# A change to a kernel

A Trainium2 kernel in Tile. Each change is traced through the code before it is run; then its result is given, and at the end why.

## The inputs

From the reference program:

~~~python
D_MODEL = 1024
BATCH = 1
SEQ = 512
DEPTH = 1
POOL_WIDTH = D_MODEL // 2
POOL_GROUPS = 4
POOL_GROUP_WIDTH = POOL_WIDTH // POOL_GROUPS
POOL_WINDOWS = (2, 4, 8, 16)
CONV_WIDTH = D_MODEL // 2
CONV_KERNEL = 31
N_BRANCHES = 2
IN_WIDTH = POOL_WIDTH + 2 * CONV_WIDTH + N_BRANCHES * D_MODEL
PEER_HEADS = 8
PEER_KEY_DIM = 256
PEER_HALF_DIM = PEER_KEY_DIM // 2
N_KEYS = 128
N_EXPERTS = N_KEYS * N_KEYS
PEER_TOPK_HALF = 16
PEER_TOPK = 16
PEER_CHUNK = 128
N_MOD = 6
EPS = 1e-6
kernel_name = "hybrid_pool_conformer_peer_adaln"
_drawn_inputs = setup_inputs
def setup_inputs(seed: int = 0) -> dict:
    key = jax.random.key(seed)
    ks = jax.random.split(key, 24)
    def nrm(k, shape, scale):
        return jax.random.normal(k, shape, jnp.float32) * scale
    def gain(k, shape):
        return 1.0 + 0.05 * jax.random.normal(k, shape, jnp.float32)
    L = DEPTH
    return {
        "x": nrm(ks[0], (BATCH, SEQ, D_MODEL), 1.0),
        "c": nrm(ks[1], (BATCH, D_MODEL), 1.0),
        "ada_w": nrm(ks[2], (L, D_MODEL, N_MOD * D_MODEL), 0.5 * D_MODEL ** -0.5),
        "ada_b": nrm(ks[3], (L, N_MOD * D_MODEL), 0.01),
        "norm1_g": gain(ks[4], (L, D_MODEL)),
        "w_in": nrm(ks[5], (L, D_MODEL, IN_WIDTH), D_MODEL ** -0.5),
        "b_in": nrm(ks[6], (L, IN_WIDTH), 0.01),
        "pool_w": nrm(ks[7], (L, POOL_GROUPS, POOL_GROUP_WIDTH, POOL_GROUP_WIDTH), POOL_GROUP_WIDTH ** -0.5),
        "pool_scale": gain(ks[8], (L, POOL_WIDTH)),
        "pool_up": nrm(ks[9], (L, POOL_WIDTH, D_MODEL), POOL_WIDTH ** -0.5),
        "dw_kernel": nrm(ks[10], (L, CONV_KERNEL, CONV_WIDTH), CONV_KERNEL ** -0.5),
        "dw_bias": nrm(ks[11], (L, CONV_WIDTH), 0.01),
        "conv_ln_g": gain(ks[12], (L, CONV_WIDTH)),
        "conv_ln_b": nrm(ks[13], (L, CONV_WIDTH), 0.01),
        "conv_out": nrm(ks[14], (L, CONV_WIDTH, D_MODEL), CONV_WIDTH ** -0.5),
        "w_out": nrm(ks[15], (L, D_MODEL, D_MODEL), D_MODEL ** -0.5),
        "norm2_g": gain(ks[16], (L, D_MODEL)),
        "w_query": nrm(ks[17], (L, D_MODEL, PEER_HEADS * PEER_KEY_DIM), D_MODEL ** -0.5),
        "sub_keys_1": nrm(ks[18], (L, N_KEYS, PEER_HALF_DIM), PEER_HALF_DIM ** -0.5),
        "sub_keys_2": nrm(ks[19], (L, N_KEYS, PEER_HALF_DIM), PEER_HALF_DIM ** -0.5),
        "expert_u": nrm(ks[20], (L, N_EXPERTS, D_MODEL), D_MODEL ** -0.5),
        "expert_v": nrm(ks[21], (L, N_EXPERTS, D_MODEL), PEER_HEADS ** -0.5),
        "final_g": gain(ks[22], (D_MODEL,)),
    }
def setup_inputs(seed=0):
    import zlib
    import numpy as np
    out = dict(_drawn_inputs(seed))
    spreads = {}
    factors = {'ada_b': 5.793,
     'norm1_g': 4.995,
     'b_in': 32.221,
     'pool_scale': 6.507,
     'dw_bias': 53.14,
     'conv_ln_g': 48.409,
     'conv_ln_b': 64.0,
     'norm2_g': 22.096}
    for name, (base, spread) in spreads.items():
        noise = np.random.default_rng([zlib.crc32(name.encode()), seed]).standard_normal(out[name].shape)
        drawn = base * np.exp(spread * noise) if base else spread * noise
        out[name] = __import__('jax').numpy.asarray(drawn.astype(out[name].dtype))
    for name, factor in factors.items():
        out[name] = (out[name] * factor).astype(out[name].dtype)
    return out
~~~

## The kernel

This version passes the check below.

~~~python
from contextlib import ExitStack
import concourse.bass as bass
import concourse.tile as tile
from concourse import mybir
from concourse.masks import make_identity
F32 = mybir.dt.float32
F16 = mybir.dt.float16
I32 = mybir.dt.int32
U32 = mybir.dt.uint32
AF = mybir.ActivationFunctionType
OP = mybir.AluOpType
AX = mybir.AxisListType
PSUM = bass.MemoryType.PSUM
P = 128
T = 512
D = 1024
NDC = D // P
NH = 8
TOPK = 16
HK = NH * TOPK
NB = 128
NA = T - NB
NTILE = 128
KCONV = 31
EPS = 1e-6
WS = 256.0
IWS = 1.0 / WS
VS = 64.0
GS = 4096.0
TG = 8
TST = 16
NS = 49
LAG, SPEND, DB, HOLD, VX = 2, 1.1, 3, 4, 1
LASTN = 3
XL = 124
GB = 3
SW = 0.8
SWE = 15
WSP = 0.25
ADAB = 3
FU = 3
BUD = 3.9
PL = ()
LNO = (1, 2, 3, 4, 5, 6, 7)
NPC = 8
UL = 6
BU, BV = 3.0, 1.0
STAIR = [TOPK // (a + 1) for a in range(TOPK)]
NCAND = sum(STAIR)
STARTS = [sum(STAIR[:a]) for a in range(TOPK)]
COLS = {}
_n = 0
for _name, _w in (("c", 8), ("ada_b", 48), ("norm1_g", 8), ("norm2_g", 8), ("b_in", 28),
                  ("pool_scale", 4), ("dw_bias", 4), ("conv_ln_g", 4), ("conv_ln_b", 4),
                  ("dw_kernel", 4 * KCONV)):
    COLS[_name] = (_n, _w)
    _n += _w
NCOLS = _n
def body(tc, xt, cols, c_row, ada_n, ada_t, win, pool_w, pup, cvo, wout, wq, keys, ut, un, vn, fg, out, dbg=None):
    nc = tc.nc
    V, A, G, PE, SP = nc.vector, nc.scalar, nc.gpsimd, nc.tensor, nc.sync
    es = ExitStack()
    const = es.enter_context(tc.tile_pool(name="const", bufs=1))
    stream = es.enter_context(tc.tile_pool(name="stream", bufs=1))
    dram = es.enter_context(tc.tile_pool(name="dram", bufs=1, space=bass.MemoryType.DRAM))
    ps_s = es.enter_context(tc.tile_pool(name="ps_s", bufs=2, space=PSUM))
    es.enter_context(tc.manual_schedule())
    def dump(name, ap):
        if dbg is not None and name in dbg:
            SP.dma_start(dbg[name], ap)
    def bc_row(ap, n):
        return bass.AP(tensor=ap.tensor, offset=ap.offset, ap=[[0, P], [1, n]])
    colt = const.tile([P, NCOLS], F32, name="colt")
    SP.dma_start(colt, cols)
    def col(name):
        o, w = COLS[name]
        return colt[:, o:o + w]
    ident = const.tile([P, P], F32, name="ident")
    make_identity(nc, ident)
    identh = const.tile([P, P], F16, name="identh")
    V.tensor_copy(identh, ident)
    ones_d = const.tile([P, P], F32, name="ones_d")
    V.memset(ones_d, 1.0 / D)
    ones_c = const.tile([P, P], F32, name="ones_c")
    V.memset(ones_c, 1.0 / 512)
    eps = const.tile([P, 1], F32, name="eps")
    V.memset(eps, EPS)
    warm = const.tile([P, 1], F32, name="warm")
    keyt = const.tile([P, 2, P], F32, name="keyt")
    h2hi = const.tile([P, NDC, T], F16, name="h2hi")
    h2lo = const.tile([P, NDC, T], F16, name="h2lo")
    h2b = const.tile([P, D], F32, name="h2b")
    gate2 = const.tile([P, D], F32, name="gate2")
    x1d = dram.tile([T // P, P, D], F32, name="x1d")
    wd = dram.tile([NA // TST, P, P, TST], F32, name="wd")
    def load_unit(src, bufs=4, pool=None):
        f = (pool or stream).tile([P, 1024], F32, name="unit_f", tag="f32", bufs=bufs)
        SP.dma_start(f, src)
        return f
    def high(f, scale, bufs=4, pool=None):
        hi = (pool or stream).tile([P, 1024], F16, name="unit_hi", tag="hi", bufs=bufs)
        A.activation(hi, f, AF.Copy, scale=scale)
        return hi
    def low(f, hi, scale, bufs=4, pool=None, eng=None):
        lo = (pool or stream).tile([P, 1024], F16, name="unit_lo", tag="lo", bufs=bufs)
        if eng is None:
            V.scalar_tensor_tensor(lo, f, scale, hi, op0=OP.mult, op1=OP.subtract)
        else:
            A.activation(f, f, AF.Copy, scale=scale)
            eng.tensor_tensor(lo, f, hi, op=OP.subtract)
        return hi, lo
    order = [8, 4, 9, 5, 0, 10, 6, 1, 11, 7, 2, 20, 21, 22, 3] + [23 + j for j in range(5)] + [12 + j for j in range(8)]
    units = [win[j] for j in order] + [pup[j] for j in range(4)] + [cvo[j] for j in range(4)]
    units += [wout[j] for j in range(8)] + [wq[j] for j in range(16)] + [ut[j] for j in range(NTILE)]
    loaded, highs, halves, used = {}, {}, {}, [0]
    def run_ahead(n, nl=4, nh=3, ns=2):
        for j in range(n, min(n + nl, len(units))):
            if j not in loaded:
                loaded[j] = load_unit(units[j])
        for j in range(n, min(n + nh, len(units))):
            if j not in highs:
                highs[j] = high(loaded[j], WS)
        for j in range(n, min(n + ns, len(units))):
            if j not in halves:
                halves[j] = low(loaded[j], highs[j], WS, eng=G if j in PL else None)
    def next_unit():
        n = used[0]
        used[0] += 1
        run_ahead(n)
        return halves.pop(n)
    def lows_ahead():
        run_ahead(used[0], nl=0, nh=0, ns=2)
    fill = []
    def spend(us, width=1):
        k = 0
        while us > 0 and fill:
            g = fill[k % min(width, len(fill))]
            try:
                us -= next(g)
                k += 1
            except StopIteration:
                fill.remove(g)
        return us
    def mm3(o, a, b, start, stop):
        PE.matmul(o, a[0], b[0], start=start, stop=False)
        PE.matmul(o, a[0], b[1], start=False, stop=False)
        PE.matmul(o, a[1], b[0], start=False, stop=stop)
    xs_ = ExitStack()
    xp = xs_.enter_context(tc.tile_pool(name="xp", bufs=1, side="right"))
    x_t = xp.tile([P, NDC, T], F32, name="x_t")
    fs = ExitStack()
    front = fs.enter_context(tc.tile_pool(name="front", bufs=1))
    pfs = ExitStack()
    psf = pfs.enter_context(tc.tile_pool(name="psf", bufs=1, space=PSUM))
    def ps():
        return psf.tile([P, 512], F32, name="mm", tag="mm", bufs=4)
    def dense(rhs, p=None):
        hi, lo = next_unit()
        p = ps()
        for k in range(NDC):
            s = slice(k * P, (k + 1) * P)
            mm3(p, (hi[:, s], lo[:, s]), (rhs[0][:, k], rhs[1][:, k]), k == 0, k == NDC - 1)
        return p
    crow = front.tile([P, D], F32, name="crow")
    cst = front.tile([P, NDC, 32], F32, name="cst")
    V.memset(cst, 0.0)
    A.activation(cst[:, :, 0], col("c"), AF.Silu)
    one = front.tile([P, 1], F32, name="one")
    V.memset(one, 1.0)
    mods = [const.tile([P, NDC], F32, name=f"mod{b}") for b in range(6)]
    sig = front.tile([P, 16, T], F32, name="sig")
    def load_ada(u):
        f = front.tile([P, D], F32, name="ada_f", tag="ada_f", bufs=ADAB)
        SP.dma_start(f, ada_t[u - 2 * NDC])
        return f
    def modulate(k, acol, scol, r, hi, lo):
        if k < NDC:
            V.scalar_tensor_tensor(sig[:, k], x_t[:, k], acol[:, k:k + 1], r, op0=OP.mult, op1=OP.mult)
            A.activation(hi[:, k], sig[:, k], AF.Identity, bias=scol[:, k:k + 1])
        if k:
            V.scalar_tensor_tensor(lo[:, k - 1], sig[:, k - 1], scol[:, k - 1:k], hi[:, k - 1],
                                   op0=OP.add, op1=OP.subtract)
    def first_units(n, psum, rhs, per_chunk, finish):
        outs = [psum() for _ in range(n)]
        n0 = used[0]
        used[0] += n
        for k in range(NDC + n):
            per_chunk(k)
            for j in range(n):
                c = k - 1 - j
                if 0 <= c < NDC:
                    hi, lo = halves[n0 + j]
                    s = slice(c * P, (c + 1) * P)
                    mm3(outs[j], (hi[:, s], lo[:, s]), (rhs[0][:, c], rhs[1][:, c]), c == 0, c == NDC - 1)
                    if c == NDC - 1:
                        halves[n0 + j] = None
                        finish(j, outs[j])
    yc = front.tile([P, 4, T], F32, name="yc")
    hhi = front.tile([P, NDC, T], F16, name="hhi")
    hlo = front.tile([P, NDC, T], F16, name="hlo")
    shift1, a1 = mods[0], mods[1]
    spare = [t.rearrange("p a b -> p (a b)").rearrange("p (k n) -> p k n", k=NDC)
             for t in (sig[:, 8:12], sig[:, 12:16], yc, h2hi.bitcast(F32), h2lo.bitcast(F32))]
    def start_load(u):
        SP.dma_start(spare[u % 5], ada_n[u].rearrange("p (k n) -> p k n", k=NDC))
    pn1 = psf.tile([P, 512], F32, name="ssq", tag="st", bufs=2)
    for k in range(0, NDC, 2):
        SP.dma_start(x_t[:, k:k + 2], xt[:, k:k + 2])
    run_ahead(0, nl=FU, nh=0, ns=0)
    for u in range(5):
        start_load(u)
    for k in range(NDC):
        sq = front.tile([P, 512], F32, name="sq", tag="rstd" if k == 0 else "sql", bufs=1 if k == 0 else 4)
        A.activation(sq, x_t[:, k], AF.Square)
        if k == 0:
            sq0 = sq
        elif k < NDC - 1:
            V.tensor_tensor(sq0, sq0, sq, op=OP.add)
    PE.matmul(pn1, ones_d, sq0, start=True, stop=False)
    PE.matmul(pn1, ones_d, sq, start=False, stop=True)
    run_ahead(0, nl=0, nh=FU, ns=FU)
    rstd = front.tile([P, 512], F32, name="rstd")
    A.activation(rstd, pn1, AF.Sqrt, bias=eps)
    b1 = front.tile([P, NDC], F32, name="b1")
    V.scalar_tensor_tensor(b1, col("ada_b")[:, 8:16], 1.0, col("norm1_g"), op0=OP.add, op1=OP.mult)
    pmod = psf.tile([P, 512], F32, name="pmod", tag="st", bufs=2)
    rows1 = {}
    def start_rows(q):
        p = ps_s.tile([P, 512], F32, name="s_ps", tag="s_ps", bufs=2)
        rows1[q] = front.tile([P, 512], F32, name="row", tag="df", bufs=2)
        for b in (1, 0):
            u = 2 * q + 1 - b
            for k in range(NDC):
                r = slice(32 * (k % 4), 32 * (k % 4) + 32)
                PE.matmul(p[r, b * 256:(b + 1) * 256], cst[:, k], spare[u % 5][:, k], start=(k < 4), stop=(k >= 4))
            if u + 5 < NDC:
                start_load(u + 5)
        A.activation(rows1[q], p, AF.Copy)
    def start_turn(q):
        row = rows1.pop(q)
        for c in range(4):
            b, k = c // 2, 2 * q + c % 2
            PE.matmul(pmod[:, b * NDC + k:b * NDC + k + 1], row[:, c * P:(c + 1) * P], one, start=True, stop=True)
        s = slice(2 * q, 2 * q + 2)
        V.tensor_tensor(shift1[:, s], pmod[:, s], col("ada_b")[:, s], op=OP.add)
        V.tensor_tensor(a1[:, s], pmod[:, NDC + 2 * q:NDC + 2 * q + 2], col("norm1_g")[:, s], op=OP.mult)
        V.tensor_tensor(a1[:, s], a1[:, s], b1[:, s], op=OP.add)
        for c in (2 * q, 2 * q + 1):
            V.scalar_tensor_tensor(sig[:, c], x_t[:, c], a1[:, c:c + 1], rstd, op0=OP.mult, op1=OP.mult)
            A.activation(hhi[:, c], sig[:, c], AF.Identity, bias=shift1[:, c:c + 1])
        for c in (2 * q, 2 * q + 1):
            V.scalar_tensor_tensor(hlo[:, c], sig[:, c], shift1[:, c:c + 1], hhi[:, c], op0=OP.add, op1=OP.subtract)
    bin_ = col("b_in")
    dwk = front.tile([P, 4 * KCONV], F32, name="dwk")
    V.tensor_scalar(dwk, col("dw_kernel"), IWS, None, op0=OP.mult)
    bws = front.tile([P, 4], F32, name="bws")
    V.tensor_scalar(bws, bin_[:, 4:8], WS, None, op0=OP.mult)
    PADC = KCONV - 1
    pw = front.tile([P, 4, P], F32, name="pw")
    rec = front.tile([P, 4, 16], F32, name="rec")
    for q in range(4):
        for i in range(16):
            G.memset(rec[:, q, i:i + 1], 1.0 / min(i + 1, 2 << q))
    mxhi = front.tile([P, 4, T], F16, name="mxhi")
    mxlo = front.tile([P, 4, T], F16, name="mxlo")
    ychi = front.tile([P, 4, T], F16, name="ychi")
    yclo = front.tile([P, 4, T], F16, name="yclo")
    def conv(q, g):
        y = ps_s.tile([P, 512], F32, name="s_ps", tag="s_ps", bufs=2)
        V.tensor_scalar(y, g[:, 0:T], dwk[:, q * KCONV:q * KCONV + 1], col("dw_bias")[:, q:q + 1],
                        op0=OP.mult, op1=OP.add)
        yield 0.6
        for i in range(1, KCONV):
            V.scalar_tensor_tensor(y, g[:, i:i + T], dwk[:, q * KCONV + i:q * KCONV + i + 1], y,
                                   op0=OP.mult, op1=OP.add)
            yield 0.68
        A.activation(yc[:, q], y, AF.Copy)
    def windows(q, p):
        pt = front.tile([P, 16 + T], F32, name="pt", bufs=2)
        G.memset(pt[:, :16], 0.0)
        A.activation(pt[:, 16:], p, AF.Identity, scale=IWS, bias=bin_[:, q:q + 1])
        cur, step = pt, 1
        while step < (2 << q):
            nx = front.tile([P, 16 + T], F32, name="win%d" % step, tag="pwa" if step in (1, 4) else "pwb", bufs=1)
            if 4 * step <= (2 << q):
                G.memset(nx[:, :16], 0.0)
            G.tensor_tensor(nx[:, 16:], cur[:, 16:], cur[:, 16 - step:16 - step + T], op=OP.add)
            cur, step = nx, 2 * step
        return cur, pt
    def pooled(q, cur, pt):
        df = front.tile([P, T], F32, name="df", tag="df", bufs=2)
        V.scalar_tensor_tensor(df, cur[:, 16:], 0.5 / (1 << q), pt[:, 16:], op0=OP.mult, op1=OP.subtract)
        V.tensor_tensor(df[:, :16], cur[:, 16:32], rec[:, q], op=OP.mult)
        V.tensor_tensor(df[:, :16], df[:, :16], pt[:, 16:32], op=OP.subtract)
        return df
    def pool_map(q, df):
        pm = ps()
        PE.matmul(pm, pw[:, q], df, start=True, stop=True)
        A.activation(mxhi[:, q], pm, AF.Copy, scale=col("pool_scale")[:, q:q + 1])
        V.scalar_tensor_tensor(mxlo[:, q], pm, col("pool_scale")[:, q:q + 1], mxhi[:, q],
                               op0=OP.mult, op1=OP.subtract)
    nada = [2 * NDC]
    adaf = []
    def ada_load():
        if nada[0] < 6 * NDC:
            adaf.append((nada[0], load_ada(nada[0])))
            nada[0] += 1
    def ada_step():
        if adaf:
            u, f = adaf.pop(0)
            b, j = divmod(u, NDC)
            G.tensor_tensor(f, f, crow, op=OP.mult)
            A.activation(f, f, AF.Copy, accum_out=mods[b][:, j:j + 1])
            if j == NDC - 1:
                G.tensor_tensor(mods[b], mods[b], col("ada_b")[:, b * 8:(b + 1) * 8], op=OP.add)
    lnorm = {}
    def ln_mean():
        lnorm["mu"] = psf.tile([P, 512], F32, name="mu", tag="st", bufs=2)
        ys = front.tile([P, 512], F32, name="ys", tag="sql", bufs=4)
        G.tensor_tensor(ys, yc[:, 0], yc[:, 1], op=OP.add)
        G.tensor_tensor(ys, ys, yc[:, 2], op=OP.add)
        lnorm["ys"] = ys
    def ln_mean2():
        PE.matmul(lnorm["mu"], ones_c, lnorm["ys"], start=True, stop=False)
        PE.matmul(lnorm["mu"], ones_c, yc[:, 3], start=False, stop=True)
    def ln_center():
        for q in range(4):
            V.tensor_tensor(yc[:, q], yc[:, q], lnorm["mu"], op=OP.subtract)
        lnorm["sq"] = []
        for q in range(4):
            sq = front.tile([P, 512], F32, name="sql", tag="sql", bufs=4)
            A.activation(sq, yc[:, q], AF.Square)
            lnorm["sq"].append(sq)
            if q in (1, 2):
                G.tensor_tensor(lnorm["sq"][0], lnorm["sq"][0], sq, op=OP.add)
    def ln_var():
        pv = psf.tile([P, 512], F32, name="var", tag="st", bufs=2)
        PE.matmul(pv, ones_c, lnorm["sq"][0], start=True, stop=False)
        PE.matmul(pv, ones_c, lnorm["sq"][3], start=False, stop=True)
        lnorm["r"] = front.tile([P, 512], F32, name="rstdc", tag="rstd")
        A.activation(lnorm["r"], pv, AF.Sqrt, bias=eps)
    def ln_scale():
        V.reciprocal(lnorm["r"], lnorm["r"])
        for q in range(4):
            V.tensor_tensor(yc[:, q], yc[:, q], lnorm["r"], op=OP.mult)
    def ln_silu():
        run_ahead(used[0], nl=3, nh=3, ns=2)
        for q in range(4):
            A.activation(yc[:, q], yc[:, q], AF.Silu, scale=col("conv_ln_g")[:, q:q + 1],
                         bias=col("conv_ln_b")[:, q:q + 1])
            A.activation(ychi[:, q], yc[:, q], AF.Copy)
    def ln_low():
        for q in range(4):
            V.tensor_tensor(yclo[:, q], yc[:, q], ychi[:, q], op=OP.subtract)
    LN = (ln_mean, ln_mean2, ln_center, ln_var, ln_scale, ln_silu, ln_low)
    at = {}
    def after(n, f, *a):
        at.setdefault(n, []).append((f, a))
    gated, wins, dfs = {}, {}, {}
    def do_df(q):
        dfs[q] = pooled(q, *wins[q])
    def do_map(q):
        pool_map(q, dfs[q])
    def unit_out(n, p):
        j = order[n]
        budget = BUD
        if 8 <= j < 12:
            sg = gated[j - 8] = front.tile([P, T], F32, name="sg", bufs=2)
            A.activation(sg, p, AF.Sigmoid, scale=IWS, bias=bin_[:, j:j + 1])
        elif 4 <= j < 8:
            g = front.tile([P, PADC + T], F32, name="glu", bufs=4)
            G.memset(g[:, :PADC], 0.0)
            V.scalar_tensor_tensor(g[:, PADC:], p, bws[:, j - 4:j - 3], gated[j - 4], op0=OP.add, op1=OP.mult)
            fill.append(conv(j - 4, g))
            budget -= 0.7
        elif j < 4:
            wins[j] = windows(j, p)
            after(n + 2, do_df, j)
            after(n + 4, do_map, j)
        else:
            A.activation(sig[:, j - 12], p, AF.Sigmoid, scale=IWS, bias=bin_[:, j:j + 1])
        if n >= FU:
            lows_ahead()
        for f, a in at.get(n, []):
            f(*a)
            budget -= 0.8
        ada_step()
        ada_load()
        spend(budget, 2)
        if not fill and n > 12 and "c" not in lnorm:
            lnorm["c"] = n
            for k, f in zip(LNO, LN):
                after(n + k, f)
    V.reciprocal(rstd, rstd)
    used[0] = FU
    outs = [ps() for _ in range(FU)]
    start_rows(0)
    start_turn(0)
    start_rows(1)
    run_ahead(FU, nl=2, nh=0, ns=0)
    SP.dma_start(crow, bc_row(c_row, D))
    SP.dma_start(pw, pool_w)
    SP.dma_start(keyt, keys)
    ada_load()
    for q in range(4):
        if q == 3:
            A.activation(crow, crow, AF.Silu)
            run_ahead(FU, nl=2, nh=1, ns=1)
        for j in range(FU):
            hi, lo = halves[j]
            for k in (2 * q, 2 * q + 1):
                s = slice(k * P, (k + 1) * P)
                mm3(outs[j], (hi[:, s], lo[:, s]), (hhi[:, k], hlo[:, k]), k == 0, k == NDC - 1)
            if j == 0 and q < 3:
                start_turn(q + 1)
            if j == FU - 1 and q < 2:
                start_rows(q + 2)
            if q == 3:
                del halves[j]
                unit_out(j, outs[j])
    dump("hhi", hhi)
    for n in range(FU, len(order)):
        unit_out(n, dense((hhi, hlo)))
    nu = len(order)
    if fill:
        spend(1e9, 2)
        for f in LN:
            f()
    dump("yc", yc)
    def half(rhs):
        hi, lo = next_unit()
        r = []
        for jj in range(2):
            p = ps()
            for k in range(4):
                s = slice(k * 256 + jj * P, k * 256 + (jj + 1) * P)
                mm3(p, (hi[:, s], lo[:, s]), (rhs[0][:, k], rhs[1][:, k]), k == 0, k == 3)
            r.append(p)
        return r
    for u in range(4):
        for jj, p in enumerate(half((mxhi, mxlo))):
            j = 2 * u + jj
            V.scalar_tensor_tensor(sig[:, j], p, IWS, sig[:, j], op0=OP.mult, op1=OP.mult)
        lows_ahead()
        for f, a in at.get(nu + u, []):
            f(*a)
        ada_step()
        ada_load()
    mghi, mglo = hhi, hlo
    mg_lows = []
    def mg_low(j, m):
        V.tensor_tensor(mglo[:, j], m, mghi[:, j], op=OP.subtract)
    for u in range(4):
        for jj, p in enumerate(half((ychi, yclo))):
            j = 2 * u + jj
            m = front.tile([P, T], F32, name="m", tag="sql", bufs=4)
            V.scalar_tensor_tensor(m, p, IWS, sig[:, 8 + j], op0=OP.mult, op1=OP.mult)
            G.tensor_tensor(m, m, sig[:, j], op=OP.add)
            A.activation(mghi[:, j], m, AF.Copy)
            mg_lows.append((j, m))
            if len(mg_lows) > 1:
                mg_low(*mg_lows.pop(0))
        lows_ahead()
        ada_step()
        ada_load()
    mg_low(*mg_lows.pop(0))
    while adaf or nada[0] < 6 * NDC:
        ada_step()
        ada_load()
    gate1, shift2, a2 = mods[2], mods[3], mods[4]
    V.tensor_scalar(gate1, gate1, IWS, None, op0=OP.mult)
    V.scalar_tensor_tensor(a2, a2, 1.0, col("norm2_g"), op0=OP.add, op1=OP.mult)
    pn2 = psf.tile([P, 512], F32, name="ssq2", tag="st", bufs=2)
    sqs = {}
    A.activation(warm, eps, AF.Sqrt)
    for j in range(NDC):
        p = dense((mghi, mglo))
        V.scalar_tensor_tensor(x_t[:, j], p, gate1[:, j:j + 1], x_t[:, j], op0=OP.mult, op1=OP.add)
        sqs[j] = front.tile([P, 512], F32, name="sq2", tag="sql", bufs=4) if j else yc[:, 0]
        A.activation(sqs[j], x_t[:, j], AF.Square)
        lows_ahead()
        if 0 < j < NDC - 1:
            G.tensor_tensor(sqs[0], sqs[0], sqs[j], op=OP.add)
    PE.matmul(pn2, ones_d, sqs[0], start=True, stop=False)
    PE.matmul(pn2, ones_d, sqs[NDC - 1], start=False, stop=True)
    dump("x1t", x_t)
    rstd2 = front.tile([P, 512], F32, name="rstd2", tag="rstd")
    A.activation(rstd2, pn2, AF.Sqrt, bias=eps)
    V.reciprocal(rstd2, rstd2)
    pfs.close()
    prs = ExitStack()
    psr = prs.enter_context(tc.tile_pool(name="psr", bufs=1, space=PSUM))
    def natural(src, dst, hf):
        p = psr.tile([P, 4, P], F32, name="nat", tag="w", bufs=3)
        for k in range(4):
            src(p[:, k], hf * 4 + k)
        A.activation(dst, p.rearrange("p a b -> p (a b)"), AF.Copy)
    def x1_piece(t, hf):
        xs = sig[:, 8 + 2 * t + hf] if t < 3 else xp.tile([P, 512], F32, name="xs", tag="xs", bufs=2)
        natural(lambda o, k: PE.transpose(o, x_t[:, k, t * P:(t + 1) * P], ident), xs, hf)
        SP.dma_start(x1d[t, :, hf * 512:(hf + 1) * 512], xs)
    pieces = [(x1_piece, (t, hf)) for t in range(4) for hf in range(2)]
    for f, a in pieces[:NPC]:
        f(*a)
    pieces = pieces[NPC:]
    n2 = used[0]
    def second_chunk(k):
        e = max(2, k - NDC + 2)
        run_ahead(n2, nl=min(k + 4, 6), nh=e + 1, ns=e)
        if k <= NDC:
            modulate(k, a2, shift2, rstd2, h2hi, h2lo)
    def q_tile():
        return psr.tile([P, 512], F32, name="q_ps", tag="q", bufs=2)
    firsts = {}
    first_units(2, q_tile, (h2hi, h2lo), second_chunk, firsts.__setitem__)
    fs.close()
    ring = es.enter_context(tc.tile_pool(name="ring", bufs=1, reuse_waits="tile"))
    bsel = es.enter_context(tc.tile_pool(name="bsel", bufs=1, reuse_waits="tile"))
    rs = ExitStack()
    sel = rs.enter_context(tc.tile_pool(name="sel", bufs=1, reuse_waits="tile"))
    S = {}
    cur = {}
    def u_steps(n):
        while n > 0:
            if not cur:
                cur.update(i=len(S), k=0, w=next_unit(), p=ps_s.tile([P, 512], F32, name="s_ps", tag="s_ps", bufs=2)[:, 0:NA])
            k = cur["k"]
            hi, lo = cur["w"]
            s = slice(k * P, (k + 1) * P)
            mm3(cur["p"], (hi[:, s], lo[:, s]), (h2hi[:, k, NB:], h2lo[:, k, NB:]), k == 0, k == NDC - 1)
            cur["k"] += 1
            n -= 1
            if cur["k"] == UL:
                lows_ahead()
            if cur["k"] == NDC:
                sg = ring.tile([P, NA], F32, name="s_sb", tag="s_sb", bufs=NS)
                A.activation(sg, cur["p"], AF.Gelu_apprx_tanh, scale=IWS)
                S[cur["i"]] = sg
                cur.clear()
    i16 = bsel.tile([P, TOPK, NH], F16, name="i16")
    for j in range(TOPK):
        G.memset(i16[:, j], float(j))
    i128 = sel.tile([P, P], F16, name="i128")
    G.iota(i128, pattern=[[1, P]], base=0, channel_multiplier=0, allow_small_or_imprecise_dtypes=True)
    vals, idxs = [[[(sel if t else bsel).tile([P, NH, TOPK], dt, name=f"{n}{t}{s}", tag=f"{n}{t}{s}") for s in range(2)]
                   for t in range(4)] for n, dt in (("v", F32), ("i", U32))]
    def h2_piece(hf):
        def src(o, k):
            PE.matmul(o, h2hi[:, k, 0:P], identh, start=True, stop=False)
            PE.matmul(o, h2lo[:, k, 0:P], identh, start=False, stop=True)
        natural(src, h2b[:, hf * 512:(hf + 1) * 512], hf)
    gbs = {}
    def gate_bc(hf):
        gbs[hf] = xp.tile([P, 4, P], F32, name="gb", tag="xs", bufs=2)
        for k in range(4):
            A.activation(gbs[hf][:, k], mods[5][:, hf * 4 + k:hf * 4 + k + 1].to_broadcast([P, P]), AF.Copy)
    def gate_piece(hf):
        def src(o, k):
            PE.matmul(o, gbs[hf][:, k % 4], ident, start=True, stop=True)
        natural(src, gate2[:, hf * 512:(hf + 1) * 512], hf)
    pieces += [(f, (hf,)) for f in (h2_piece, gate_bc, gate_piece) for hf in range(2)]
    def top16(ch, sc):
        hd, hf = divmod(ch, 2)
        vi = [(vals[t][hf], idxs[t][hf], wqp.tile([P, P], F32, name="s2", bufs=4)) for t in range(4)]
        for t, (v, ix, s2) in enumerate(vi):
            V.max(v[:, hd, 0:8], sc[:, t])
        for t, (v, ix, s2) in enumerate(vi):
            V.max_index(ix[:, hd, 0:8], v[:, hd, 0:8], sc[:, t])
        for t, (v, ix, s2) in enumerate(vi):
            V.match_replace(s2, v[:, hd, 0:8], sc[:, t], -3.0e38)
        for t, (v, ix, s2) in enumerate(vi):
            V.max(v[:, hd, 8:16], s2)
        for t, (v, ix, s2) in enumerate(vi):
            V.max_index(ix[:, hd, 8:16], v[:, hd, 8:16], s2)
    top = sel.tile([P, 4, NH, TOPK], F32, name="top")
    pos = sel.tile([P, 4, NH, TOPK], U32, name="pos")
    def select(h0, t, pool=None, top=top, pos=pos):
        pool = pool or sel
        v1, v2 = [v[:, h0:h0 + 4] for v in vals[t]]
        cand = pool.tile([P, 4, NCAND], F32, name="cand", bufs=2)
        def add(a0, na, nb, o0):
            o = cand[:, :, o0:o0 + na * nb].rearrange("p h (a b) -> p h a b", b=nb)
            V.tensor_tensor(o, v1[:, :, a0:a0 + na].unsqueeze(3).to_broadcast([P, 4, na, nb]),
                            v2[:, :, None, 0:nb].to_broadcast([P, 4, na, nb]), op=OP.add)
        for a in range(5):
            add(a, 1, STAIR[a], STARTS[a])
        add(5, 3, 2, STARTS[5])
        add(8, 8, 1, STARTS[8])
        yield 0.8
        hs = range(4)
        s2 = [pool.tile([P, NCAND], F32, name="c2", bufs=8) for h in hs]
        for h in hs:
            V.max(top[:, t, h0 + h, 0:8], cand[:, h])
        yield 0.5
        for h in hs:
            V.max_index(pos[:, t, h0 + h, 0:8], top[:, t, h0 + h, 0:8], cand[:, h])
        yield 0.5
        for h in hs:
            V.match_replace(s2[h], top[:, t, h0 + h, 0:8], cand[:, h], -3.0e38)
        yield 0.5
        for h in hs:
            V.max(top[:, t, h0 + h, 8:16], s2[h])
        yield 0.5
        for h in hs:
            V.max_index(pos[:, t, h0 + h, 8:16], top[:, t, h0 + h, 8:16], s2[h])
        yield 0.5
    wqs = ExitStack()
    wqp = wqs.enter_context(tc.tile_pool(name="wqp", bufs=1, reuse_waits="tile"))
    qs = {}
    for ch in range(17):
        if ch < 16:
            if ch < 2:
                p = firsts[ch]
            else:
                hi, lo = next_unit()
                p = q_tile()
                for k in range(NDC):
                    s = slice(k * P, (k + 1) * P)
                    mm3(p, (hi[:, s], lo[:, s]), (h2hi[:, k], h2lo[:, k]), k == 0, k == NDC - 1)
                lows_ahead()
                if ch == 15:
                    run_ahead(used[0], nl=4, nh=4, ns=3)
            qs[ch] = wqp.tile([P, 512], F32, name="qs", bufs=2)
            A.activation(qs[ch], p, AF.Copy, scale=IWS)
        if ch:
            p2 = psr.tile([P, 4, P], F32, name="sc_ps", tag="sc", bufs=1)
            for t in range(4):
                PE.matmul(p2[:, t], qs[ch - 1][:, t * P:(t + 1) * P], keyt[:, (ch - 1) % 2], start=True, stop=True)
            sc = wqp.tile([P, 4, P], F32, name="sc", bufs=3)
            A.activation(sc, p2, AF.Copy)
            top16(ch - 1, sc)
        if ch == 8:
            for t in range(1, 4):
                fill.append(select(0, t))
        if ch < SWE:
            spend(SW)
        if pieces:
            f, a = pieces.pop(0)
            f(*a)
    assert not pieces
    dump("h2b", h2b)
    wqs.close()
    xs_.close()
    aT = sel.tile([P, 2, NA, 2], F16, name="aT")
    gT = sel.tile([P, 2, NA, 2], F16, name="gT")
    gL = sel.tile([P, NA], F32, name="gL")
    ss_ = ExitStack()
    sel2 = ss_.enter_context(tc.tile_pool(name="sel2", bufs=1, side="right", reuse_waits="tile"))
    def tree_sum(x, n):
        while n > 1:
            h = n // 2
            V.tensor_tensor(x[:, 0:h], x[:, 0:h], x[:, n - h:n], op=OP.add)
            n = n - h
            yield 0.07 + n * HK / 1024 * 0.55
    late = []
    slot = 0
    ex = sel2.tile([P, 4, NH, TOPK], F32, name="ex")
    sm = sel2.tile([P, 4, NH], F32, name="sm")
    gt = sel2.tile([P, 4, HK], F32, name="gt")
    def softmax():
        tv = top[:, 1:].rearrange("p t h k -> p (t h) k")
        V.tensor_tensor(ex[:, 1:].rearrange("p t h k -> p (t h) k"), tv, tv[:, :, 0:1].to_broadcast([P, 3 * NH, TOPK]),
                        op=OP.subtract)
        late.append((exps, (), slot))
        yield 0.5
    def exps():
        A.activation(ex[:, 1:], ex[:, 1:], AF.Exp)
        fill.insert(0, gates())
    def gates():
        sv = sm[:, 1:].rearrange("p t h -> p (t h)")
        V.tensor_reduce(sv, ex[:, 1:].rearrange("p t h k -> p (t h) k"), axis=AX.X, op=OP.add)
        V.reciprocal(sv, sv)
        yield 0.8
        for t in range(1, 4):
            V.tensor_tensor(gt[:, t].rearrange("p (k h) -> p k h", h=NH), ex[:, t].rearrange("p h k -> p k h"),
                            sm[:, t, None, :].to_broadcast([P, TOPK, NH]), op=OP.mult)
            done.add(t)
            yield 0.2
    bs = {}
    def block0(pool):
        top = pool.tile([P, 1, NH, TOPK], F32, name="top0")
        pos = pool.tile([P, 1, NH, TOPK], U32, name="pos0")
        yield from select(0, 0, pool, top, pos)
        yield from select(4, 0, pool, top, pos)
        ex = pool.tile([P, NH, TOPK], F32, name="ex0")
        sv = pool.tile([P, NH], F32, name="sm0")
        V.tensor_tensor(ex, top[:, 0], top[:, 0, :, 0:1].to_broadcast([P, NH, TOPK]), op=OP.subtract)
        A.activation(ex, ex, AF.Exp)
        yield 0.2
        bs["bgate"] = bsel.tile([P, HK], F32, name="bgate", tag="v00")
        bs["pre"] = bsel.tile([P, HK], F32, name="pre", tag="v01")
        yield from decode(0, pool, pos)
        V.tensor_reduce(sv, ex, axis=AX.X, op=OP.add)
        V.reciprocal(sv, sv)
        V.tensor_tensor(bs["bgate"].rearrange("p (k h) -> p k h", h=NH), ex.rearrange("p h k -> p k h"),
                        sv[:, None, :].to_broadcast([P, TOPK, NH]), op=OP.mult)
    done = set()
    def decode(t, sel2, pos=pos):
        pf = sel2.tile([P, HK], F16, name="pf", bufs=2 if t else 1)
        V.tensor_copy(pf.rearrange("p (k h) -> p k h", h=NH), pos[:, t].rearrange("p h k -> p k h"))
        ge = sel2.tile([P, 15, HK], F16, name="ge", tag="ge", bufs=DB if t else 1)
        yield 0.2
        for j in range(15):
            V.tensor_scalar(ge[:, j], pf, float(STARTS[j + 1]), 64.0 + STAIR[j], op0=OP.is_ge, op1=OP.mult)
            if j % 5 == 4:
                yield 0.5
        yield from tree_sum(ge, 15)
        gi = sel2.tile([P, HK], I32, name="gi", bufs=2 if t else 1)
        ra = sel2.tile([P, 2, HK], F16, name="ra", bufs=2 if t else 1)
        V.tensor_copy(gi, ge[:, 0])
        yield 0.15
        V.tensor_single_scalar(gi, gi, 6, op=OP.arith_shift_right)
        yield 0.15
        V.tensor_copy(ra[:, 0], gi)
        yield 0.15
        V.scalar_tensor_tensor(pf, ra[:, 0], 64.0, pf, op0=OP.mult, op1=OP.add)
        yield 0.2
        V.tensor_tensor(ra[:, 1], pf, ge[:, 0], op=OP.subtract)
        yield 0.15
        it = sel2.tile([P, 2, HK], F16, name="it", bufs=3 if t else 1)
        for s in range(2):
            ixh = sel2.tile([P, TOPK, NH], F16, name="ixh", bufs=2 if t else 1)
            V.tensor_copy(ixh, idxs[t][s].rearrange("p h a -> p a h"))
            eq = sel2.tile([P, TOPK, HK], F16, name="eq", tag="ge", bufs=DB if t else 1)
            V.tensor_tensor(eq.rearrange("p a (k h) -> p a k h", h=NH),
                            ra[:, s].rearrange("p (k h) -> p k h", h=NH)[:, None].to_broadcast([P, TOPK, TOPK, NH]),
                            i16[:, :, None, :].to_broadcast([P, TOPK, TOPK, NH]), op=OP.is_equal)
            yield 1.3
            V.tensor_tensor(eq.rearrange("p a (k h) -> p a k h", h=NH),
                            eq.rearrange("p a (k h) -> p a k h", h=NH),
                            ixh[:, :, None, :].to_broadcast([P, TOPK, TOPK, NH]), op=OP.mult)
            yield 1.2
            yield from tree_sum(eq, TOPK)
            V.tensor_copy(it[:, s], eq[:, 0])
            yield 0.1
        if t == 0:
            ef = sel2.tile([P, HK], F32, name="ef", bufs=1)
            V.scalar_tensor_tensor(ef, it[:, 0], 128.0, it[:, 1], op0=OP.mult, op1=OP.add)
            bs["eidx"] = bsel.tile([P, HK], I32, name="eidx", tag="i00")
            V.tensor_copy(bs["eidx"], ef)
            return
        late.append((turn, (t, it), slot))
    def turn(t, it):
        c0 = (t - 1) * P
        assert t in done
        for s in range(2):
            pt_ = psr.tile([P, P], F16, name="tp", tag="q", bufs=2)
            PE.transpose(pt_, it[:, s], identh)
            A.activation(aT[:, s, c0:c0 + P], twice(pt_), AF.Copy)
        pt_ = psr.tile([P, P], F32, name="tpg", tag="sc", bufs=1)
        PE.transpose(pt_, gt[:, t], ident)
        A.activation(gT[:, 0, c0:c0 + P], twice(pt_), AF.Copy, scale=GS)
        V.scalar_tensor_tensor(gL[:, c0:c0 + P], pt_, GS, gT[:, 0, c0:c0 + P, 0], op0=OP.mult, op1=OP.subtract)
        A.activation(gT[:, 1, c0:c0 + P], twice(gL[:, c0:c0 + P]), AF.Copy)
    def twice(ap):
        return ap[:, :, None].to_broadcast([P, P, 2])
    def one_hots(g):
        t0 = g * TG
        o1, o2, oh, ol = [wpool.tile([P, TG, P], F16, name=n, bufs=2) for n in ("o1", "o2", "oh", "ol")]
        shape = [P, TG, P // 2, 2]
        def pairs(x):
            return x.rearrange("p t (i w) -> p t i w", w=2)
        def bc(ap):
            return ap[:, t0:t0 + TG, None, :].to_broadcast(shape)
        iota = i128.rearrange("p (i w) -> p i w", w=2)[:, None].to_broadcast(shape)
        V.tensor_tensor(pairs(o2), bc(aT[:, 1]), iota, op=OP.is_equal)
        V.tensor_tensor(pairs(o1), bc(aT[:, 0]), iota, op=OP.is_equal)
        V.tensor_tensor(pairs(oh), pairs(o2), bc(gT[:, 0]), op=OP.mult)
        V.tensor_tensor(pairs(ol), pairs(o2), bc(gT[:, 1]), op=OP.mult)
        return o1, oh, ol
    wst = [None]
    def w_build(g, o):
        o1, oh, ol = o
        t0 = g * TG
        if t0 % TST == 0:
            wst[0] = wpool.tile([P, P, TST], F32, name="wst", bufs=2)
        for q in range(TG // 4):
            p = psr.tile([P, 4, P], F32, name="w_ps", tag="w", bufs=3)
            for j in range(4):
                t = q * 4 + j
                PE.matmul(p[:, j], oh[:, t], o1[:, t], start=True, stop=False)
                PE.matmul(p[:, j], ol[:, t], o1[:, t], start=False, stop=True)
            c = t0 % TST + q * 4
            A.activation(wst[0][:, :, c:c + 4].rearrange("p i t -> p t i"), p, AF.Copy, scale=1.0 / GS)
        if (t0 + TG) % TST == 0:
            SP.dma_start(wd[t0 // TST], wst[0])
    def selection():
        for t in range(1, 4):
            yield from select(4, t)
        yield from softmax()
        fill.append(decodes(1, 3))
        fill.append(decodes(2))
    def decodes(*ts):
        for t in ts:
            yield from decode(t, sel2)
    fill.append(selection())
    slot = 0
    while fill or late:
        u_steps(4)
        slot += 1
        while late and late[0][2] + LAG <= slot:
            f, a, _ = late.pop(0)
            f(*a)
        if slot > 1:
            spend(SPEND, 2)
    ss_.close()
    ws_ = ExitStack()
    wpool = ws_.enter_context(tc.tile_pool(name="wpool", bufs=1, side="right", reuse_waits="tile"))
    NG = NA // TG
    hots = one_hots(0)
    owed = 0.0
    left = [max(0, (NS - HOLD - len(S)) * NDC)]
    for g in range(NG):
        nxt = one_hots(g + 1) if g + 1 < NG else None
        n = left[0] // (NG - g)
        left[0] -= n
        u_steps(n)
        w_build(g, hots)
        owed = spend(owed + WSP)
        hots = nxt
    assert not fill
    u_steps((NS - len(S)) * NDC - cur.get("k", 0))
    ws_.close()
    rs.close()
    prs.close()
    main = es.enter_context(tc.tile_pool(name="main", bufs=1, reuse_waits="tile"))
    psv = es.enter_context(tc.tile_pool(name="psv", bufs=1, space=PSUM))
    b0s = ExitStack()
    fill.append(block0(b0s.enter_context(tc.tile_pool(name="b0", bufs=1, side="right", reuse_waits="tile"))))
    bw = main.tile([P, HK], F32, name="bw")
    bacc = main.tile([P, D], F32, name="bacc")
    acc = [[psv.tile([P, 512], F32, name=f"acc{t}{h}") for h in range(2)] for t in range(NA // P)]
    W8 = 8
    NBUF = 4
    def gather(n):
        t = gp[0].tile([P, D], F32, name="gat", tag="gat", bufs=NBUF)
        k = n % HK
        G.indirect_dma_start(out=t, out_offset=None, in_=un if n < HK else vn,
                             in_offset=bass.IndirectOffsetOnAxis(ap=bs["eidx"][:, k:k + 1], axis=0))
        return t
    gat, gp = {}, []
    def gather_ahead(n):
        for m in range(n, min(n + NBUF, 2 * HK)):
            if m not in gat:
                gat[m] = gather(m)
    def b_step(n):
        gather_ahead(n)
        t = gat.pop(n)
        gat[n] = None
        if n < HK:
            V.scalar_tensor_tensor(t, t, 1.0, h2b, op0=OP.mult, op1=OP.mult, accum_out=bs["pre"][:, n:n + 1])
            return
        k = n - HK
        if k == 0:
            A.activation(bw, bs["pre"], AF.Gelu_apprx_tanh)
            V.tensor_tensor(bw, bw, bs["bgate"], op=OP.mult)
            V.tensor_scalar(bacc, t, bw[:, 0:1], None, op0=OP.mult)
        else:
            V.scalar_tensor_tensor(bacc, t, bw[:, k:k + 1], bacc, op0=OP.mult, op1=OP.add)
    vl, vs, gs, wr = {}, {}, {}, {}
    def v_ahead(i, nl, ns):
        own = len(S) < NTILE or i == 0
        if not own:
            nl, ns = nl + VX, ns + VX
        kw = dict(bufs=2, pool=main) if own else {}
        kh = dict(bufs=3, pool=main) if own else {}
        for j in range(i, min(i + nl, NTILE)):
            if j not in vl:
                vl[j] = load_unit(vn[j * P:(j + 1) * P, :], **kw)
        for j in range(i, min(i + ns, NTILE)):
            if j not in vs:
                vs[j] = low(vl[j], high(vl[j], VS, **kh), VS, **kh)
    def w_load(b):
        if b < NTILE // W8 and b not in wr:
            wr[b] = main.tile([P, NA // TST, W8, TST], F32, name="wr", bufs=2)
            SP.dma_start(wr[b].rearrange("p c i t -> p c (i t)"),
                         wd[:, :, b * W8:(b + 1) * W8, :].rearrange("c p i t -> p c (i t)"))
    def g_tile(i, between=None):
        if i >= NTILE:
            return
        g = main.tile([P, NA], F32, name="g", bufs=2)
        V.tensor_tensor(g.rearrange("p (c t) -> p c t", t=TST), S[i].rearrange("p (c t) -> p c t", t=TST),
                        wr[i // W8][:, :, i % W8, :], op=OP.mult)
        ghi = main.tile([P, NA], F16, name="ghi", bufs=GB)
        glo = main.tile([P, NA], F16, name="glo", bufs=GB)
        A.activation(ghi, g, AF.Copy)
        if between:
            between()
        V.tensor_tensor(glo, g, ghi, op=OP.subtract)
        gs[i] = ghi, glo
    hs = [slice(h * 512, (h + 1) * 512) for h in range(2)]
    rows = {}
    def rows_half(t, h):
        if h == 0:
            rows[t] = (gp[0].tile([P, D], F32, name="y", tag="gat", bufs=NBUF),
                       [main.tile([P, 512], F32, name="yfg", tag=g, bufs=3) for g in ("hi", "lo")],
                       main.tile([P, 2], F32, name="rsd", bufs=2))
        y, z, r = rows[t][0][:, hs[h]], rows[t][1][h], rows[t][2][:, h:h + 1]
        sq = ps_s.tile([P, 512], F32, name="ysq", tag="s_ps", bufs=2)
        E = V if t else G
        if t == 0:
            E.tensor_tensor(y, bacc[:, hs[h]], gate2[:, hs[h]], op=OP.mult)
        else:
            V.scalar_tensor_tensor(y, acc[t - 1][h], 1.0 / VS, gate2[:, hs[h]], op0=OP.mult, op1=OP.mult)
        E.tensor_tensor(y, y, xr[t][:, hs[h]], op=OP.add)
        A.activation(sq, y, AF.Square, accum_out=r)
        E.tensor_tensor(z, y, fgt[:, hs[h]], op=OP.mult)
    def rows_norm(t):
        r = rows[t][2]
        V.tensor_tensor(r[:, 0:1], r[:, 0:1], r[:, 1:2], op=OP.add)
        A.activation(r[:, 0:1], r[:, 0:1], AF.Sqrt, scale=1.0 / D, bias=eps)
    def rows_out(t):
        y, z, r = rows[t]
        V.reciprocal(r[:, 0:1], r[:, 0:1])
        for h in range(2):
            if t == 2 or t == 3 and h == 1:
                V.tensor_scalar(y[:, hs[h]], z[h], r[:, 0:1], None, op0=OP.mult)
            else:
                A.activation(y[:, hs[h]], z[h], AF.Copy, scale=r[:, 0:1])
            SP.dma_start(out[t * P:(t + 1) * P, hs[h]], y[:, hs[h]])
    v_ahead(0, 2, 2)
    w_load(0)
    w_load(1)
    g_tile(0)
    g_tile(1)
    def v_mul(i, t, st, sp, halves=(0, 1)):
        vhi, vlo = vs[i]
        ghi, glo = gs[i]
        ts_ = slice(t * P, (t + 1) * P)
        for h in halves:
            PE.matmul(acc[t][h], ghi[:, ts_], vhi[:, h * 512:(h + 1) * 512], start=st, stop=False)
            PE.matmul(acc[t][h], ghi[:, ts_], vlo[:, h * 512:(h + 1) * 512], start=False, stop=False)
        for h in halves:
            PE.matmul(acc[t][h], glo[:, ts_], vhi[:, h * 512:(h + 1) * 512], start=False, stop=sp)
    bn, due = 0, 0.0
    def b_due():
        nonlocal bn, due
        if due < bn + 1 or bn >= 2 * HK:
            return False
        if fill:
            due -= 1
            spend(1.1)
            if not fill:
                b0s.close()
                gp.append(es.enter_context(tc.tile_pool(name="gp", bufs=1, side="right", reuse_waits="tile")))
                gather_ahead(0)
                due = 0.0
        else:
            b_step(bn)
            bn += 1
        return True
    for i in range(NTILE - LASTN):
        due += BU if len(S) < NTILE else BV
        if len(S) < NTILE:
            u_steps(2 * NDC if i == 0 else NDC)
        v_ahead(i, 3, 2)
        if i % W8 == 0 and i:
            w_load(i // W8 + 1)
        g_tile(i + 2, b_due)
        for t in range(NA // P):
            v_mul(i, t, i == 0, False)
        vs[i] = gs[i] = None
        while b_due():
            pass
        if i == XL:
            fgt = main.tile([P, D], F32, name="fgt", tag="f32", bufs=2)
            SP.dma_start(fgt, bc_row(fg, D))
            xr = {0: main.tile([P, D], F32, name="xr", tag="f32", bufs=2)}
            SP.dma_start(xr[0], x1d[0])
    while bn < 2 * HK:
        b_step(bn)
        bn += 1
    for t in (1, 2, 3):
        xr[t] = load_unit(x1d[t])
    i = NTILE - LASTN
    v_ahead(i, LASTN, LASTN)
    for j in range(i, NTILE):
        if j not in gs:
            g_tile(j)
    for h in range(2):
        rows_half(0, h)
    for t in range(NA // P):
        for h in range(2):
            for j in range(i, NTILE):
                v_mul(j, t, False, j == NTILE - 1, (h,))
        rows_half(t + 1, 0)
        rows_norm(t)
        rows_half(t + 1, 1)
        if t == NA // P - 1:
            rows_norm(t + 1)
        rows_out(t)
    rows_out(NA // P)
    es.close()
def layouts(inputs):
    import numpy as np
    a = {k: np.asarray(v) for k, v in inputs.items()}
    def colv(v):
        return v.reshape(-1, P).T
    def lhs_units(w):
        n = w.shape[1] // P
        return w.reshape(NDC, P, n, P).transpose(2, 1, 0, 3).reshape(n, P, D)
    def half_units(w):
        return w.reshape(4, P, 4, 256).transpose(2, 1, 0, 3).reshape(4, P, D)
    cols = {n: colv(a[n].reshape(-1)) for n in ("c", "ada_b", "norm1_g", "norm2_g", "b_in", "pool_scale",
                                                "dw_bias", "conv_ln_g", "conv_ln_b")}
    cols["dw_kernel"] = a["dw_kernel"][0].reshape(KCONV, 4, P).transpose(2, 1, 0).reshape(P, 4 * KCONV)
    d = {
        "xt": a["x"][0].T.reshape(NDC, P, T).transpose(1, 0, 2),
        "cols": np.concatenate([cols[n] for n in COLS], axis=1),
        "c_row": a["c"].reshape(1, D),
        "ada_n": np.stack([a["ada_w"][0][:, b * D + q * 256:b * D + (q + 1) * 256].reshape(NDC, P, 256)
                           .transpose(1, 0, 2).reshape(P, 2 * D) for q in range(4) for b in (1, 0)]),
        "ada_t": a["ada_w"][0][:, 2 * D:].T.reshape(4 * NDC, P, D),
        "win": lhs_units(a["w_in"][0]),
        "pool_w": a["pool_w"][0].transpose(1, 0, 2),
        "pup": half_units(a["pool_up"][0]),
        "cvo": half_units(a["conv_out"][0]),
        "wout": lhs_units(a["w_out"][0]),
        "wq": lhs_units(a["w_query"][0]),
        "keys": np.stack([a["sub_keys_1"][0].T, a["sub_keys_2"][0].T], axis=1),
        "ut": a["expert_u"][0].reshape(NTILE, P, NDC, P).transpose(0, 3, 2, 1).reshape(NTILE, P, D),
        "un": a["expert_u"][0],
        "vn": a["expert_v"][0],
        "fg": a["final_g"].reshape(1, D),
    }
    return {k: np.ascontiguousarray(v) for k, v in d.items()}
def kernel(**inputs):
    import concourse.bacc as bacc
    from concourse.bass_utils import run_bass_kernel_spmd
    arrays = layouts(inputs)
    nc = bacc.Bacc("TRN2", target_bir_lowering=False, num_devices=1)
    aps = {k: nc.dram_tensor(k, v.shape, mybir.dt.from_np(v.dtype), kind="ExternalInput").ap()
           for k, v in arrays.items()}
    out = nc.dram_tensor("out", (T, D), F32, kind="ExternalOutput").ap()
    with tile.TileContext(nc, schedule_with_timeline_sim=True) as tc:
        body(tc, out=out, **aps)
    r = run_bass_kernel_spmd(nc, [arrays], core_ids=[0])
    return r.results[0]["out"].reshape(1, T, D)
~~~

## The check

Each version is built for the chip and then run in the instruction-level simulator with its race detector on. The run must end, and the outputs must be finite and agree with the reference within bounds. A version can fail by a data race, a semaphore race, a deadlock, NaN or inf, wrong values, a read of memory that it has not written, or a refusal by the build. The simulator fills memory that was never written with NaN and refuses most reads of bytes that still belong to an earlier tile. Tile gives a tile its slot at its first write; tiles of one tag take their slots in the order in which the code first writes them, while other ready work may be reordered; a deadlock over slots is found when the kernel is built.

## Change 1, to the kernel above

~~~diff
--- before.py
+++ after.py
@@ -403,9 +403,11 @@
     SP.dma_start(keyt, keys)
     ada_load()
     for q in range(4):
+        if q == 2:
+            run_ahead(FU, nl=0, nh=2, ns=0)
         if q == 3:
+            run_ahead(FU, nl=0, nh=0, ns=2)
             A.activation(crow, crow, AF.Silu)
-            run_ahead(FU, nl=2, nh=1, ns=1)
         for j in range(FU):
             hi, lo = halves[j]
             for k in (2 * q, 2 * q + 1):
@@ -944,7 +946,7 @@
                 b0s.close()
                 gp.append(es.enter_context(tc.tile_pool(name="gp", bufs=1, side="right", reuse_waits="tile")))
                 gather_ahead(0)
-                due = 0.0
+                due = -BU
         else:
             b_step(bn)
             bn += 1
~~~

### Trace

1. The hunks.
- Hunk 1: adds `run_ahead(FU, nl=0, nh=2, ns=0)` at q == 2, adds `run_ahead(FU, nl=0, nh=0, ns=2)` at q == 3 ahead of the Silu on `crow`, removes `run_ahead(FU, nl=2, nh=1, ns=1)`. Touches tags "hi" and "lo" of `stream` (4 slots each), units 3 and 4, ScalarE and VectorE order. No PSUM bank or shape changes.
- Hunk 2: `due = 0.0` becomes `due = -BU` (-3.0). Touches the trip on which each `b_step` is traced, tag "gat" (4 slots), `bs["pre"]`, `bw`, `bacc`.

2. Are units 3 and 4 loaded before `high` reads them? `run_ahead(FU, nl=2, nh=0, ns=0)` stands before the loop and fills `loaded[3]` and `loaded[4]`. The removed call's `nl=2` loaded nothing new. At q == 3, `low(loaded[j], highs[j], ...)` for j = 3, 4 finds the highs set at q == 2. Both lookups succeed.

3. Tag "f32", 4 slots. Units 0, 1, 2 were loaded early by `run_ahead(0, nl=FU, nh=0, ns=0)` and split by `run_ahead(0, nl=0, nh=FU, ns=FU)`; their only readers are `high` and `low`. Load 3 takes the fourth slot, load 4 a slot freed after `low` of unit 0. Nothing there depends on the q loop.

4. Tag "hi", 4 slots. `highs[0..2]` hold three slots. Their last readers are the `mm3(outs[j], (hi[:, s], lo[:, s]), ...)` lines: q = 0 reads k = 0, 1; q = 2 reads k = 4, 5; q = 3 reads k = 6, 7. So hi 0 is released only after the matmuls of q = 3, j = 0, k = 7. In the passing code the loop allocated only hi 3 (fourth slot); hi 4 came from `next_unit` in the first `dense`, after the loop. Now q == 2 writes hi 3 into the fourth slot and hi 4 is the fifth tile, `A.activation(hi, f, AF.Copy, scale=scale)`, which needs a release of hi 0, 1 or 2.

5. What does that release need? The k = 6, 7 matmuls read `hhi[:, k]`, written in `start_turn(3)` by `A.activation(hhi[:, c], sig[:, c], AF.Identity, ...)` for c = 6, 7. `start_turn(q + 1)` with q = 2, j = 0 is traced after the new `run_ahead`, on the same engine as high 4. `start_rows(3)` was traced at q = 1, j = 2, so its ScalarE copy precedes high 4 and is no part of this. ScalarE program order: high 3, high 4, hhi 6, hhi 7.

6. Does ScalarE keep that order? The Trainium skill, "PSUM — Partial Sum Buffer", states that the ScalarE and VectorE queues are strict FIFO. The body enters `tc.manual_schedule()`; whether it pins each engine's queue to program order is decided in lines not printed. The name and the hand-paced `spend` budgets point to program order. In that order: high 4 needs hi 0's slot, the slot needs the k = 7 matmul on unit 0, that matmul needs hhi 7, and hhi 7 stands behind high 4. Units 1 and 2 need hhi 7 as well, so no other slot frees. The cycle is closed. If Tile may move hhi 6 and 7 past the blocked write, they carry no "hi" tag and the cycle opens.

7. Tag "lo" at q == 3. lo 3 takes the fourth slot; lo 4 needs lo 0, released after q = 3, j = 0. Those matmuls need `hlo[:, 6:8]`, traced in `start_turn(3)` during q = 2, ahead of low 4 on VectorE. `outs[0]` already holds its bank. This wait resolves on its own; it only sits downstream of high 4.

8. The Silu on `crow` now follows both highs. Its first reader is `G.tensor_tensor(f, f, crow, ...)` in `ada_step` from `unit_out(0, ...)`, traced later, so the value is ready by dependency.

9. Hunk 2. When `fill` empties, `bn` is 0. With `due = -3.0`, `due < bn + 1` holds, `b_due` returns False. The next trip adds 3.0 to give 0.0, still False; the trip after gives 3.0 and runs steps 0, 1, 2. The first steps shift by one trip. Any left over are run by `while bn < 2 * HK: b_step(bn)`, before `rows_half(0, h)` reads `bacc` and before `y` takes a "gat" slot. Order n = 0..255 is kept, so `pre` is complete before k == 0 reads it. Values are unaffected.

10. Weighing. Hunk 2 and the "lo" tag close. The one fault is the fifth "hi" tile, written on ScalarE ahead of the hhi 6 and 7 writes that free its slot. Under the manual schedule this holds on every run and would be met at build. The doubt is whether reordering survives `manual_schedule`. The forecast is a deadlock over slots.

Verdict before the run: it deadlocks (chance of passing: 20 in 100).

### Result

The version deadlocked.

~~~text
DeadlockException: Deadlock detected!
Tile ada_f_496 (needed by I-497, InstDMACopy from kernel.py::174) is waiting for a slot of tag 'ada_f' (without tag= or offset=, a tile's tag is its name) of pool 'front' (bufs=3); all of that tag's slots are held by ada_f_313, ada_f_465, ada_f_478.
Tile unit_hi_417 (needed by I-418, InstActivation from kernel.py::102) is waiting for a slot of tag 'hi' of pool 'stream' (bufs=4); all of that tag's slots are held by unit_hi_157, unit_hi_159, unit_hi_161, unit_hi_415.
If the tiles on a line above must be live at the same time, raise bufs= for their tag or give some of them another tag.
  line 1037, in kernel: with tile.TileContext(nc, schedule_with_timeline_sim=True) as tc:
~~~

## Trying a fix

Steps 4 to 6 found it: `unit_hi_417` is unit 4's high, and 157, 159, 161 and 415 are the highs of units 0 to 3. `ada_f_496` waits downstream, behind the blocked ScalarE. The repair must keep unit 4's high out of q == 2.

~~~diff
--- before.py
+++ after.py
@@ -405,7 +405,7 @@
     for q in range(4):
         if q == 2:
-            run_ahead(FU, nl=0, nh=2, ns=0)
+            run_ahead(FU, nl=0, nh=1, ns=0)
         if q == 3:
-            run_ahead(FU, nl=0, nh=0, ns=2)
+            run_ahead(FU, nl=0, nh=0, ns=1)
             A.activation(crow, crow, AF.Silu)
         for j in range(FU):
~~~

Only unit 3's high is written at q == 2, into the free fourth slot, so `hhi` 6 and 7 follow it unblocked. `ns=1` asks for no missing `highs[4]`. The first `dense` makes unit 4's pair after units 0 to 2 are read, as in the passing kernel. No tile or space is added. What remains open is hunk 2, which the deadlock hid: its later steps keep their order and are drained by the final loop. Chance of passing: 93 in 100.

The patched version passed the check.

The run confirms that with one high at q == 2 the cycle over the slots is gone, and that hunk 2 passes with it; neither hunk was tested alone, and the patched version was not run on a chip. It cures the fault for the check, giving up the early split of unit 4. "must keep unit 4's high out of q == 2" is too strong: a place in q == 2 after `start_turn(3)` also avoids the cycle. That hunk 2's later steps "are drained by the final loop" is wrong: by the yields of `block0`, `fill` empties in trip i = 4. From there `due` still grows to 266 before the change and to 263 after it within the trips, so all 256 steps run there and the final loop has none left.

## Why change 1 failed

The deciding rule comes from the message and the code: under `tc.manual_schedule()` the blocked write was not overtaken, so a write that waits for a slot must not stand on its engine ahead of a write that the slot's release needs. Before the change, only unit 3's high was made inside the loop, in the free fourth slot; unit 4's came in the first `dense`, traced after every read of units 0 to 2.

On a chip. The build stops while the instructions are being ordered, so no program exists and nothing reaches a chip.

The trace in hindsight. Steps 4 to 6 decided it, and they hold. Step 6 rested on unprinted lines of `tc.manual_schedule()` and took program order as likely; the deadlock bears that out, since the blocked ScalarE write was not overtaken. The trace did not foresee the 'ada_f' line, which likely follows from the same blocked write. The patched version keeps `due = -BU`, and its pass agrees with step 9.

To carry over. When a prefetch into a tagged pool is moved earlier under a manual schedule, count the live tiles of that tag against `bufs`. For the tile that exceeds it, check that every instruction of the same engine that the releasing reader needs, directly or through other engines, is traced ahead of the new write.
